# A change to a kernel

A Trainium2 kernel in raw Bass. Each change is traced through the code before it is run; then its result is given, and at the end why.

## The inputs

From the reference program:

~~~python
D_MODEL = 2048
BATCH = 1
SEQ = 256
DEPTH = 2
NORM_EPS = 1e-6
BLOCK = 128
LRU_WIDTH = 1024
LRU_BLOCKS = 8
LRU_BLOCK_DIM = LRU_WIDTH // LRU_BLOCKS
CONV_WIDTH = 4
LRU_C = 8.0
SWA_Q_HEADS = 16
SWA_KV_HEADS = 2
SWA_HEAD_DIM = 64
SWA_GROUP = SWA_Q_HEADS // SWA_KV_HEADS
SWA_WIDTH = SWA_Q_HEADS * SWA_HEAD_DIM
SWA_KV_WIDTH = SWA_KV_HEADS * SWA_HEAD_DIM
WINDOW = 128
EVEN_SPLITS = [LRU_WIDTH, LRU_WIDTH, SWA_WIDTH, SWA_KV_WIDTH, SWA_KV_WIDTH, SWA_WIDTH]
EVEN_IN = sum(EVEN_SPLITS)
EVEN_MIX = LRU_WIDTH + SWA_WIDTH
MLA_HEADS = 8
MLA_Q_RANK = 768
MLA_KV_RANK = 512
MLA_NOPE = 128
MLA_ROPE = 64
MLA_V = 128
MLA_WIDTH = MLA_HEADS * MLA_V
ROPE_THETA = 10000.0
DIFF_HEADS = 8
DIFF_QK = 64
DIFF_V = 2 * DIFF_QK
DIFF_QK_WIDTH = DIFF_HEADS * 2 * DIFF_QK
DIFF_WIDTH = DIFF_HEADS * DIFF_V
DIFF_LAYER_IDX = 1
DIFF_LAMBDA_INIT = 0.8 - 0.6 * math.exp(-0.3 * DIFF_LAYER_IDX)
ODD_IN = sum(ODD_SPLITS)
ODD_MIX = MLA_WIDTH + DIFF_WIDTH
GRID_W = 64
CTX_LEN = 256
def setup_inputs(seed=0):
    out = dict(first_inputs(seed))
    for name, value in second_inputs(seed + 1).items():
        if name != "x":
            out[name + "_2"] = value
    return out
def setup_inputs(seed=0):
    import zlib
    import numpy as np
    out = dict(_drawn_inputs(seed))
    spreads = {}
    factors = {'l0_gate_x_b': 8.0,
     'l0_gate_a_b': 8.0,
     'l0_sinks': 6.919,
     'l1_q_norm': 8.0,
     'l1_kv_norm': 8.0,
     'l1_lambda_q2': 4.414,
     'l1_lambda_k2': 3.03,
     'l1_subln': 4.736,
     'norm_w_2': 4.799,
     'final_norm_w_2': 2.816}
    for name, (base, spread) in spreads.items():
        noise = np.random.default_rng([zlib.crc32(name.encode()), seed]).standard_normal(out[name].shape)
        drawn = base * np.exp(spread * noise) if base else spread * noise
        out[name] = __import__('jax').numpy.asarray(drawn.astype(out[name].dtype))
    for name, factor in factors.items():
        out[name] = (out[name] * factor).astype(out[name].dtype)
    return out
~~~

## The kernel

This version passes the check below. Parts that the changes do not touch are left out, as marked.

~~~python
from contextlib import ExitStack
import numpy as np
import concourse.bass as bass
from concourse import mybir
F32 = mybir.dt.float32
F32R = mybir.dt.float32r
ALU = mybir.AluOpType
ACT = mybir.ActivationFunctionType
AX = mybir.AxisListType.X
ds = bass.ds
P = 128
T = 256
TT = T // P
D = 2048
KT = D // P
EPS = 1e-6
N_PARAM, N_MISC = (7, 7), 7
RING = 4
SLOT = 1152
LRU_W = 1024
SWA_Q, SWA_KV, SWA_D = 1024, 128, 64
C_K = 2 * LRU_W + SWA_Q
C_V = C_K + SWA_KV
C_G = C_V + SWA_KV
Q_RANK, KV_RANK, ROPE_D = 768, 512, 64
CQ_T, CKV_T = Q_RANK // P, KV_RANK // P
C_MG = Q_RANK + KV_RANK + ROPE_D
C_DIFF = C_MG + 1024
MLA_SCALE = float(192) ** -0.5
LAMBDA_INIT = 0.8 - 0.6 * float(np.exp(-0.3))
RET_H = 8
K_SCALE = float(128) ** -0.5
NEG = -1.0e30
STAGES = [("lru", 4, 8), ("kv", 1, 8), ("swa", 4, 8), ("out0", 4, 8),
          ("cq", 3, 8), ("diff", 4, 16), ("mla", 4, 8), ("out1", 4, 8),
          ("ret", 8, 16), ("four", 8, 8), ("out2", 4, 16), ("conv", 16, 16), ("out3", 4, 16)]
DMAS = {"lru": 2, "kv": 5, "swa": 2, "out0": 1, "cq": 1, "diff": 1, "mla": 1, "out1": 1,
        "ret": 2, "four": 2, "out2": 1, "conv": 1, "out3": 1}
COUNT = {s: n for s, n, _ in STAGES}
# ... lines 40 to 45 stand in the diff
for _s, _n, _p in STAGES:
    PIECE0[_s], BANK0[_s], FULL0[_s], LAND0[_s] = _g, _b, _f, _l
    _g, _b, _f = _g + _n * _p, _b + _n * len(BANKS[_s]), _f + _n * FULLS[_s]
    _l += _n * _p // RING * 16 * DMAS[_s]
ADA_RING, ADA_N, ADA_K = 4, 512, D // P
_units = [("swa", i, (0, 1, 5, 6)) for i in range(4)] + [("out0", i, range(8)) for i in (1, 2, 3)]
_units += [("cq", i, range(8)) for i in (1, 2)] + [("diff", i, (0, 1, 2, 3, 4, 9, 10, 11, 12, 13)) for i in range(4)]
_units += [("mla", i, (4, 5, 5, 5, 6, 6, 6, 7)) for i in (1, 2, 3)] + [("out1", 1, range(8))]
ADA_AT, ADA_SUM = {}, {}
_where = [(s, i, p) for s, i, ps in _units for p in ps]
for _n, _at in enumerate(_where):
    ADA_AT[_at] = ADA_AT.get(_at, ()) + (_n,)
_first = [(s, i) for s in ("swa", "out0", "cq", "diff", "mla", "out1") for i in range(COUNT[s])]
for _n in range(8):
    _s, _i, _p = _where[ADA_K * (_n + 1) - 1]
    ADA_SUM[_first[_first.index((_s, _i)) + 1]] = _n
# ... lines 62 to 68 stand in the diff
ADA_B, G_Q, G_KV, G_SUB, C_X = (1, 0), (1, 96), (1, 102), (1, 106), (1, 107)
CONV3_W, C_CTX = (2, 0), (2, 96)
def constants():
    f = np.float32
    ident = np.eye(P, dtype=f)
    i = np.arange(P)[:, None]
    j = np.arange(P)[None, :]
    causal = np.where(j <= i, 0.0, NEG).astype(f)
    before = np.where(j > i, 0.0, NEG).astype(f)
    zero = np.zeros((P, P), f)
    band = np.concatenate([causal, before, causal], 1)
    full = np.concatenate([causal, zero, causal], 1)
    pos = np.arange(T, dtype=f)
    def rotation(half):
        m = np.zeros((P, P), f)
        for d in range(half):
            m[half + d, d] = -1.0
            m[d, half + d] = 1.0
        return m
    def tables(ang):
        c, s = np.cos(ang).astype(f), np.sin(ang).astype(f)
        return np.concatenate([c, c], 0), np.concatenate([s, s], 0)
    freq = (f(10000.0) ** (-np.arange(32, dtype=f) / f(32))).astype(f)
    cos64, sin64 = tables((pos[None, :] * freq[:, None]).astype(f))
    rot = rotation(32)
    rot[64:, 64:] = rot[:64, :64]
    first = np.concatenate([ident, band, full, np.concatenate([cos64, cos64], 0),
                            np.concatenate([sin64, sin64], 0), rot], 1)
    inv = (f(10000.0) ** (-np.arange(32, dtype=f) / f(32))).astype(f)
# ... lines 98 to 114 left out
    return np.ascontiguousarray(first, dtype=f), np.ascontiguousarray(second, dtype=f)
def build(nc, d, out, stop_after=None):
    ctx = ExitStack()
    with ctx:
# ... lines 119 to 195 left out
        PS = ctx.enter_context(nc.psum_tensor("banks", [P, 8, 512], F32))
        def bank(n):
            return PS[:, n, :]
# ... lines 199 to 202 left out
        A, B, C, E0 = 0, 1, 2, 4
# ... lines 204 to 212 left out
        s_free = sem("proj_banks_free")
        s_aw = [sem(f"ada_landed{k}") for k in range(ADA_RING)]
        s_au = sem("ada_piece_used")
        s_aps = sem("ada_cols_in_psum")
# ... lines 217 to 240 left out
        S = {}
        for stage, names in {
            "lru": ("conv", "gates", "gate", "tanh", "sig", "y"),
            "swa": ("gate", "scores", "max", "exp", "prob", "probT", "probT_sb", "o", "y"),
            "cq": ("squares", "sums", "mean", "root", "gained", "hi", "lo"),
            "diff": ("gate", "scores", "max", "exp", "prob", "probT", "probT_sb", "o", "sq", "sum", "mean", "root", "y"),
# ... lines 247 to 255 left out
        last = order if stop_after is None else order[:order.index(stop_after) + 1]
        def wanted(stage):
            return stage in last
        def stage_loop(eng, stage, unit, post, before):
            for first, end in LOOPS.get(stage, [(0, 1), (1, COUNT[stage])]):
# ... lines 261 to 263 left out
                    unit(first, (lambda p: post(p, first - 1)) if first else before, first)
                else:
                    with eng.Fori(first, end) as i:
                        unit(i, lambda p: post(p, i - 1), first)
        def nothing(p):
            pass
        def squeezed(post, i):
            def hook(p):
                post(2 * p, i)
                post(2 * p + 1, i)
            return hook
        def placed(steps):
            def hook(p):
                for step in steps.get(p, ()):
                    step()
            return hook
        NORM_BANKS = {0: 0, 1: 8, 3: 16, 4: 24, 5: 32}
        def ada_steps(stage, first, i, p):
            if (stage, first, p) in ADA_AT:
                return [(a, a % ADA_K) for a in ADA_AT[stage, first, p]]
            if stage == "ret":
                return [(ADA_K * (i + ADA_RET) + q, q) for q in SIXTEENTHS.get(p, ())]
            if stage == "four" and 1 <= first < 5:
                return [(ADA_K * (i - 1 + ADA_FOUR) + q, q) for q in EIGHTHS.get(p, ())]
            if stage == "conv" and 1 <= first < 5:
                return [(ADA_K * (i - 1 + ADA_CONV) + q, q) for q in SIXTEENTHS.get(p, ())]
            return []
        def ada_ring_of(stage):
            return {"ret": ada_ring2, "four": ada_ring3, "conv": ada_ring3}.get(stage, ada_ring)
# ... lines 293 to 299 stand in the diff
                return n + ADA_RET, 4 * n + 48, 7, acc_x2, None, 0, 2
            if stage == "four" and 2 <= first < 6:
                return i - 2 + ADA_FOUR, 4 * (i - 2) + 32, 2, acc_x2, None, 0, 2
            if stage == "conv" and 2 <= first < 6:
                return i - 2 + ADA_CONV, 4 * (i - 2) + 80, 7, acc_x2, None, 0, 2
            return None
        FOURS = [(4 * q, 4) for q in range(4)]
        GROUPS = {"out0": FOURS, "out1": [FOURS[0], FOURS[2], FOURS[3], FOURS[1]]}
        GROUPS["out2"] = GROUPS["out3"] = [(2 * q, 2) for q in range(8)] + [(KT + f, n) for f, n in FOURS]
        MIX0 = {"out0": 0, "out1": 4, "out2": 8, "out3": 20}
        def out_cols(i):
            return i * -512 + (D - 512)
        NORM_OF = {"lru": 0, "cq": 1, "ret": 4, "conv": 5}
        def out_pair(stage, p):
            return (0, 1, 4, 5, 6, 7, 2, 3)[p] if stage == "out1" else p
        @block.sync
        def _(sp):
            for t in range(TT):
                sp.dma_start(x[:, t, :], d["x"][0, t * P:(t + 1) * P, :]).then_inc(s_x[t], 16)
            def two_blocks(t, src):
                return lambda r: r[:, 512 * t:512 * t + 512].rearrange("p (s n) -> p s n", s=2), src
            def sources(stage, i, p):
                if stage == "lru":
                    w = d["l0_w_in"][:, 0:2 * LRU_W].rearrange("(t p) (s n) -> p t s n", p=P, s=2)
                    return [two_blocks(t, w[:, 2 * p + t, :, ds(256 * i, 256)]) for t in range(2)]
                if stage == "kv":
                    w = d["l0_w_in"].rearrange("(t p) n -> p t n", p=P)
                    kk = w[:, 2 * p:2 * p + 2, C_K:C_K + SWA_KV].rearrange("p t (g n) -> p t g n", g=2)
                    def dup(t, n):
# ... lines 329 to 333 left out
                if stage == "swa":
# ... lines 335 to 339 left out
                if stage in ("out0", "out1", "out2", "out3"):
                    name = {"out0": "l0_w_out", "out1": "l1_w_out", "out2": "ev_w_out_2", "out3": "od_w_out_2"}[stage]
# ... lines 342 to 345 left out
                    return [(lambda r: r[:, 0:1024].rearrange("p (t n) -> p t n", t=2),
                             w[:, 2 * out_pair(stage, p):2 * out_pair(stage, p) + 2, ds(out_cols(i), 512)])]
                if stage == "cq":
# ... lines 349 to 352 left out
                if stage == "diff":
# ... lines 354 to 444 left out
        gate_rows = scr_b[:, 2560:4608]
        gate_diag = view(scr_b[:, 0:2048], 16, P)
        out_t = view(scr_b[:, 0:1024], TT, 512)
# ... lines 448 to 455 left out
        def cols(stage, i, p):
            if stage == "mla":
                return 1152 if p >= 6 else 1024
            if stage == "cq" and isinstance(i, int) and i == 2:
                return 640
            return width(stage, i)
        def layouts(stage, i, p):
# ... lines 463 to 470 left out
            if stage == "cq" and isinstance(i, int) and i == 2:
                def part(at, first, width):
                    return (lambda r: r[:, 0:768].rearrange("p (t c) -> p t c", t=2)[:, :, at:at + width],
# ... lines 474 to 476 left out
        def bank_count(stage, i, n):
            return BANK0[stage] + len(BANKS[stage]) * i + n
        def all_left(stage, i):
            return bank_count(stage, i, len(BANKS[stage]))
# ... lines 481 to 490 left out
        def mix_dst(stage, kt):
            if stage == "out0" and kt < 8:
                return cn, kt
            second = stage in ("out2", "out3") and not (isinstance(kt, int) and kt >= KT)
            return (act2, kt) if second else (act, kt % KT)
        @block.gpsimd
        def _(pool):
# ... lines 498 to 514 left out
            if wanted("ret"):
                pool.wait_ge(s_yl, MIX0["out1"] + len(GROUPS["out1"]))
# ... lines 517 to 528 left out
            if wanted("out3"):
                pool.wait_ge(s_yl, MIX0["out3"] + len(GROUPS["out3"]))
                pool.dma_start(gain_bc, d["final_norm_w_2"].partition_broadcast(P)).then_inc(s_gain, 16)
        @block.scalar
        def _(sc):
# ... lines 534 to 569 left out
            def chunk_sums(i):
                for t in range(TT):
                    last = nc.scalar.activation(junk[:, 512 * t:512 * t + 512], x[:, t, ds(out_cols(i), 512)], ACT.Square,
                                                accum_out=parts[:, t, ds(i, 1)])
                return last
            def out_sums(stage):
                def added(i):
                    nc.scalar.drain()
                    if stage in ("out0", "out1"):
                        sc.wait_ge(s_free, all_left(stage, i))
                    else:
                        sc.wait_ge(s_added, (0 if stage == "out2" else COUNT["out2"]) + i + 1)
# ... lines 582 to 589 left out
            def mix(stage, q):
                kt, n = GROUPS[stage][q]
                dst, at = mix_dst(stage, kt)
                copy(dst[:, at:at + n, 0:T], yt[:, kt:kt + n, :]).then_inc(s_yh, 1)
            def mix_pair(i):
                copy(act2[:, ds(2 * i, 2), 0:T], yt[:, ds(2 * i, 2), :]).then_inc(s_yh, 1)
            def lru(p, i):
                s = S["lru"]
                if p == 2:
                    sc.wait_ge(s["y"], i + 1)
                    full(sc, "lru", i, 1)
                    copy(lru_x[:, :, 3:259], halves(bank(A))).then_inc(s_free, 1)
# ... lines 602 to 623 left out
            def kv(p, i=0):
                if p == 2:
                    full(sc, "kv", 0, 2)
                    for h in range(4):
                        last = copy(kT4[:, h, :], halves(bank(A))[:, h // 2, :])
# ... lines 629 to 645 left out
            def swa(p, i):
                s = S["swa"]
                if p == 2:
# ... lines 649 to 651 left out
                    full(sc, "swa", i, 1)
                    copy(swa_q, bank(A), scale=SWA_D ** -0.5).then_inc(s_free, 1)
                    full(sc, "swa", i, 2)
# ... lines 655 to 664 left out
            def cq_evac(i, last):
                full(sc, "cq", i, 1)
                if not last:
                    copy(zc[:, ds(4 * i, 2), :], halves(bank(A))).then_inc(s_free, 1)
                    full(sc, "cq", i, 2)
                    copy(zc[:, ds(4 * i + 2, 2), :], halves(bank(B))).then_inc(s_free, 1)
                else:
                    copy(zc[:, 8:10, :], halves(bank(A))).then_inc(s_free, 1)
                    full(sc, "cq", i, 2)
                    copy(k_raw[:, :], PS[:, B, 0:T]).then_inc(s_free, 1)
            def cq(p, i):
                if p == 2:
                    cq_evac(i, False)
            def cq_end(p, i=2):
                s = S["cq"]
# ... lines 680 to 689 left out
            def diff(p, i):
                s = S["diff"]
                if p == 2:
                    if isinstance(i, int) and i == 0:
                        sc.wait_ge(S["cq"]["lo"], 1)
                    sc.wait_ge(s["y"], i + 1)
                    full(sc, "diff", i, 1)
                    copy(at_q, bank(A), scale=64 ** -0.5).then_inc(s_free, 1)
                    full(sc, "diff", i, 2)
                    copy(at_k, bank(B)).then_inc(s_free, 1)
                    full(sc, "diff", i, 3)
                    copy(at_g, bank(C)).then_inc(s_free, 1)
                    full(sc, "diff", i, 4)
# ... lines 703 to 718 left out
            def mla(p, i):
                s = S["mla"]
                if p == 2:
# ... lines 722 to 725 left out
                    copy(at_q, bank(A), scale=MLA_SCALE).then_inc(s_free, 1)
# ... lines 727 to 736 left out
            def ret(p, i):
                s = S["ret"]
                if p == 2:
                    sc.wait_ge(s["y"], i + 1)
                    full(sc, "ret", i, 1)
                    copy(ret_qk, bank(A)).then_inc(s_free, 1)
# ... lines 743 to 775 left out
            def four(p, i):
                s = S["four"]
                if p == 2:
                    sc.wait_ge(s["y"], i + 1)
                    full(sc, "four", i, 1)
                    copy(four_u, bank(A)).then_inc(s_free, 1)
# ... lines 782 to 791 left out
            def conv(p, i):
                s = S["conv"]
                if p == 2:
                    sc.wait_ge(s["y"], i + 1)
                    full(sc, "conv", i, 1)
                    copy(conv_b, bank(A)).then_inc(s_free, 1)
# ... lines 798 to 803 left out
            def gate_rows_copy(n):
                sc.wait_ge(s_gb, n)
                copy(view(gate_rows, 4, 512), PS[:, 4:8, :]).then_inc(s_gr, 1)
# ... lines 807 to 881 left out
            if wanted("kv"):
                split("kv")(0, lambda p: lru(p, COUNT["lru"] - 1))
                def swa_and_mix(p, i):
                    swa(p, i)
                    if i == 1 and p in (0, 5):
                        sc.wait_ge(S["lru"]["y"], COUNT["lru"] + 1)
                        mix("out0", p // 5)
                stage_loop(sc, "swa", split("swa"), swa_and_mix, kv)
            if wanted("out0"):
                n = COUNT["swa"] - 1
                post0, sums0 = out_sums("out0")
                stage_loop(sc, "out0", split("out0"), post0, placed({
                    2: [step(swa, 2, n), projections_through("out0"), *mixes("out0", 2), step(swa, 4, n)],
                    5: [step(swa, 6, n)],
                    6: [y_ready("swa"), *mixes("out0", 3)]}))
            if wanted("cq"):
                split("cq")(0, placed(after_out(1, sums0)))
                with sc.Fori(1, 2) as i:
                    split("cq")(i, lambda p: cq(p, i - 1))
                split("cq")(2, lambda p: cq(p, 1))
            if wanted("diff"):
                stage_loop(sc, "diff", split("diff"), diff, cq_end)
                def mla_and_mix(p, i):
                    mla(p, i)
                    if i == COUNT["mla"] - 2 and p in (6, 7):
                        sc.wait_ge(s_used, pieces_before("mla", i + 1) + 4)
                        mix("out1", p - 6)
                stage_loop(sc, "mla", split("mla"), mla_and_mix, squeezed(diff, COUNT["diff"] - 1))
            if wanted("out1"):
                n = COUNT["mla"] - 1
                post1, sums1 = out_sums("out1")
                stage_loop(sc, "out1", split("out1"), post1, placed({
                    0: mixes("out1", 2),
                    2: [step(mla, 2, n), step(mla, 4, n)],
                    5: [step(mla, 6, n)],
                    6: [y_ready("mla"), *mixes("out1", 3)]}))
# ... lines 918 to 927 left out
            if wanted("out2"):
                n = COUNT["four"] - 1
                post2, sums2 = out_sums("out2")
                stage_loop(sc, "out2", split("out2"), post2, placed({
                    1: [lambda: mix_pair(KT // 2 - 1), step(four, 2, n)],
                    3: [step(four, 4, n), projections_through("out2"), *mixes("out2", 8, 9)],
                    4: mixes("out2", 10),
                    5: [step(four, 6, n)],
                    7: [y_ready("four"), *mixes("out2", 11)],
# ... lines 937 to 947 left out
            if wanted("out3"):
                n = COUNT["conv"] - 1
                post3, sums3 = out_sums("out3")
                stage_loop(sc, "out3", split("out3"), post3, placed({
                    1: [lambda: mix_pair(KT // 2 - 1)],
                    2: [step(conv, 2, n), projections_through("out3"), *mixes("out3", 8, 9)],
                    4: mixes("out3", 10),
                    7: [y_ready("conv"), *mixes("out3", 11)],
# ... lines 956 to 963 left out
        def _(ve):
# ... lines 965 to 968 left out
            def ada_column(group):
                n, first, bank, _, c, _, _ = group
                ve.wait_ge(s_aps, n + 1)
                r = tt(ada_x[:, ds(first, 4)], PS[:, bank, 500:504], pcol(ADA_B, first, 4), ALU.add)
                if c is not None:
                    r = tt(ada_c[:, ds(first, 4)], PS[:, bank, 504:508], pcol(ADA_B, first, 4), ALU.add)
                r.then_inc(s_acol, 1)
            def ada_step(stage, a, k):
# ... lines 977 to 983 left out
                for c, acc in sums:
# ... lines 985 to 987 left out
                    else:
                        last = stt(acc, w, cond, acc, ALU.mult, ALU.add)
# ... lines 990 to 1007 left out
            def root(k):
                ve.wait_ge(s_n["sum"], SUMS[k] + 1)
                if k in (1, 2, 5, 6):
                    nc.vector.tensor_reduce(stat[:, 0, :], parts[:, :, :], AX, ALU.add)
                    drain()
                ts(stat[:, 1, :], stat[:, 0, :], 1.0 / D, EPS, ALU.mult, ALU.add).then_inc(s_n["mean"], 1)
# ... lines 1014 to 1020 left out
                ts(stat[:, 2, :], stat[:, 2, :], -0.5, 1.5, ALU.mult, ALU.add)
# ... lines 1022 to 1029 left out
            def tiles(k, gain, bias, order):
                buffers, _, roots = norm_scratch(k)
                for n in order:
                    tmp = buffers[:, n % buffers.shape[1], :]
                    ve.wait_ge(s_n["psum"], NORM_BANKS[k] + (7 if n < 7 else 8))
                    for h in range(2):
                        f, dst, src = 2 * n + h, tmp[:, h * T:(h + 1) * T], PS[:, n, h * T:(h + 1) * T]
                        if k == 3:
                            last = ts(dst, src, gain(f), bias(f), ALU.mult, ALU.add)
# ... lines 1039 to 1041 left out
            def lows(k, bias, dst, order):
                buffers = norm_scratch(k)[0]
                for n in order:
# ... lines 1045 to 1049 left out
                    else:
                        for h in range(2):
                            last = stt(dst[:, 2 * n + h, T:2 * T], tmp[:, h * T:(h + 1) * T], bias(2 * n + h),
                                       hi[:, h, :], ALU.add, ALU.subtract)
# ... lines 1054 to 1079 left out
            def mix(stage, q):
                kt, n = GROUPS[stage][q]
                dst, at = mix_dst(stage, kt)
                ve.wait_ge(s_yh, MIX0[stage] + q + 1)
                tt(dst[:, at:at + n, T:2 * T], yt[:, kt:kt + n, :], dst[:, at:at + n, 0:T].bitcast(F32),
# ... lines 1085 to 1089 left out
            def lru(p, i):
                s = S["lru"]
                if p == 2:
                    ve.wait_ge(s_free, bank_count("lru", i, 1))
                    xc = halves(lru_xc)
                    for b in range(2):
                        ts(xc[:, b, :], lru_x[:, b, 3:259], pcol(CONV_W, 24 + 2 * i + b),
                           pcol(CONV_B, 2 * i + b), ALU.mult, ALU.add)
                    for tap in range(3):
                        drain()
                        for b in range(2):
                            last = stt(xc[:, b, :], lru_x[:, b, tap:tap + T], pcol(CONV_W, 8 * tap + 2 * i + b),
                                       xc[:, b, :], ALU.mult, ALU.add)
# ... lines 1103 to 1106 left out
                if p == 5:
                    ve.wait_ge(s["tanh"], i + 1)
                    ts(lru_r, lru_gr, -1.0, 1.0, ALU.mult, ALU.add)
# ... lines 1110 to 1112 left out
                if p == 7:
# ... lines 1114 to 1116 left out
                    stt(lru_gr, lru_gr, 1.0, lru_r, ALU.add, ALU.mult)
# ... lines 1118 to 1120 left out
                    for b in range(2):
                        nc.vector.tensor_tensor_scan(halves(lru_xc)[:, b, :], halves(lru_gr)[:, b, :],
                                                     halves(lru_u)[:, b, :], 0.0, ALU.mult, ALU.add)
# ... lines 1124 to 1127 left out
            def scores_max(s_tile, heads, mask, first_bank, done, sink=None):
                h0, n = heads[0], len(heads)
                v = s_tile.rearrange("p (h c) -> p h c", c=384)[:, h0:h0 + n, :]
                tt(v, PS[:, first_bank + h0:first_bank + h0 + n, 0:384],
                   mask.unsqueeze(1).broadcast_to([P, n, 384]), ALU.add)
# ... lines 1133 to 1155 left out
            def swa(p, i):
                s = S["swa"]
# ... lines 1158 to 1162 left out
                if p == 4:
                    for n in range(2):
                        ve.wait_ge(s["exp"], 2 * i + n + 1)
                        tt(soft[:, 2, 4 * n:4 * n + 4], soft[:, 2, 4 * n:4 * n + 4], soft[:, 3, 4 * n:4 * n + 4], ALU.add)
# ... lines 1167 to 1173 left out
            def cq_end(p, i=2):
                s = S["cq"]
                if p == 6:
                    ve.wait_ge(s["sums"], 1)
                    ts(cq_r[:, 0, :], PS[:, 5, 0:T], 1.0 / Q_RANK, EPS, ALU.mult, ALU.add)
                    ts(cq_r[:, 1, :], PS[:, 7, 0:T], 1.0 / KV_RANK, EPS, ALU.mult, ALU.add).then_inc(s["mean"], 1)
# ... lines 1180 to 1183 left out
                    tt(k_rot[:, :], k_rot[:, :], rot, ALU.add)
# ... lines 1185 to 1196 left out
            def diff(p, i):
                s = S["diff"]
# ... lines 1199 to 1201 left out
                if p == 8:
# ... lines 1203 to 1209 left out
                    tt(v[:, :, 0, :], v[:, :, 0, :], v[:, :, 1, :], ALU.add).then_inc(s["prob"], 1)
                if p == 14:
                    ve.wait_ge(s["sum"], i + 1)
                    ts(dif_r, bank(5), 1.0 / 128, EPS, ALU.mult, ALU.add).then_inc(s["mean"], 1)
# ... lines 1214 to 1221 left out
            def mla(p, i):
                s = S["mla"]
                if p == 2:
# ... lines 1225 to 1228 left out
                    tt(mla_qr, mla_qr, mla_qr0, ALU.add).then_inc(s["rope"], 1)
# ... lines 1230 to 1239 left out
            def ret(p, i):
                s = S["ret"]
                if p == 0:
                    ts(ret_D, rel_up, lg[:, ds(i, 1)], None, ALU.mult)
                    drain()
                    stt(ret_D, rel_dn, lg[:, ds(i + RET_H, 1)], ret_D, ALU.mult, ALU.add).then_inc(s["arg"], 1)
                if p == 4:
# ... lines 1247 to 1250 left out
                    tt(ret_qk, ret_qk, ret_tmp, ALU.add).then_inc(s["rope"], 1)
# ... lines 1252 to 1259 left out
                if p == 9:
                    ve.wait_ge(s["sq"], i + 1)
                    ts(ret_stat[:, 1, :], ret_stat[:, 0, :], 1.0 / T, EPS, ALU.mult, ALU.add).then_inc(s["mean"], 1)
# ... lines 1263 to 1271 left out
            def four(p, i):
                s = S["four"]
                if p == 0:
                    ve.wait_ge(S["ret"]["y"], COUNT["ret"] + 1)
                    ve.wait_ge(s_free, bank_count("four", i, 1))
                    u = halves(four_u)
                    tt(four_e, u[:, :, P:T], u[:, :, P:0:-1], ALU.add)
                    tt(four_o, u[:, :, P:T], u[:, :, P:0:-1], ALU.subtract).then_inc(s["folded"], 1)
                if p == 7:
                    ve.wait_ge(s["o"], i + 1)
                    ve.wait_ge(s["gate"], i + 1)
                    tt(yt[:, ds(2 * i + 16, 2), :], halves(bank(7)), halves(four_g), ALU.mult).then_inc(s["y"], 1)
            def conv(p, i):
                s = S["conv"]
                if p == 3:
                    ve.wait_ge(s_free, all_left("conv", i))
                    rows = "p (b r n) -> p b r n"
                    z, v = conv_z, conv_y.rearrange(rows, b=2, r=4)
                    tt(z[:, :, :, 1:65], conv_c.rearrange(rows, b=2, r=4), conv_x.rearrange(rows, b=2, r=4),
                       ALU.mult)
                    drain()
                    for tap in (1, 0, 2):
                        for b in range(2):
                            w = pcol(CONV3_W, 32 * tap + 2 * i + b)
                            zs = z[:, b, :, tap:tap + 64]
                            if tap == 1:
                                ts(v[:, b, :, :], zs, w, None, ALU.mult)
                            else:
                                stt(v[:, b, :, :], zs, w, v[:, b, :, :], ALU.mult, ALU.add)
                        drain()
                    tt(conv_y, conv_y, conv_b, ALU.mult)
                    drain()
                    tt(yt[:, ds(2 * i, 2), :], halves(conv_y), halves(conv_g), ALU.mult).then_inc(s["y"], 1)
            def out_of(stage):
                def add(p, i):
                    if p != 2:
                        return
                    if stage in ("out0", "out1"):
# ... lines 1310 to 1321 stand in the diff
                    tt(xs, xs, out_t, ALU.add).then_inc(s_added, 1)
                    if stage == "out3":
                        drain()
                        ve.wait_ge(s_gain, 32)
                        tt(gained[:, :, ds(out_cols(i), 512)], xs,
                           gain_bc[:, ds(out_cols(i), 512)].unsqueeze(1).broadcast_to([P, TT, 512]), ALU.mult)
                return add
            def gate_diags(n, first):
                for q in range(16):
                    ts(gate_diag[:, q, :], ident[:, :], ada_x[:, first + q:first + q + 1], None, ALU.mult)\
                        .then_inc(s_gd, 1)
            def mod_gain(k, norm_col, scale):
                stt(modc[:, k, :], scale, 1.0, norm_col, ALU.add, ALU.mult)
                drain()
            for stage in ("lru", "swa", "diff", "ret", "four", "conv"):
                ve.sem_inc(S[stage]["y"], 1)
            def none(p, i):
                pass
            def step(post, n, i):
                return lambda: post(n, i)
            def mixes(stage, *groups):
                return [lambda q=q: mix(stage, q) for q in groups]
            def lambda_sums():
                ve.wait_ge(s_misc, 16 * N_MISC)
                for n in range(2):
                    prod = lam_rows[:, 2 * n, :]
                    tt(prod, prod, lam_rows[:, 2 * n + 1, :], ALU.mult)
                drain()
                for n in range(2):
                    last = nc.vector.tensor_reduce(nlam[:, n:n + 1], lam_rows[:, 2 * n, :], AX, ALU.add)
# ... lines 1352 to 1358 left out
            def parameters():
# ... lines 1360 to 1363 left out
                ts(z, e, 2.0, None, ALU.add)
                drain()
                ts(nlam[:, 0:1], nlam[:, 0:1], -LAMBDA_INIT, None, ALU.add)
# ... lines 1367 to 1373 left out
                for k in range(15, 1, -2):
                    drain()
                    stt(acc, acc, 1.0 / k, z2, ALU.add, ALU.mult)
                drain()
                stt(acc, acc, 1.0, z, ALU.add, ALU.mult)
# ... lines 1379 to 1382 left out
                tt(acc, acc, e, ALU.add)
# ... lines 1384 to 1392 left out
            def second_norm():
                add0(2, COUNT["out0"] - 1)
# ... lines 1395 to 1399 left out
            def second_block():
                add1(2, COUNT["out1"] - 1)
# ... lines 1402 to 1424 left out
            def last_block():
                add2(2, COUNT["out2"] - 1)
# ... lines 1427 to 1446 left out
            if wanted("kv"):
                split("kv")(0, lambda p: lru(p, COUNT["lru"] - 1))
                def swa_and_mix(p, i):
                    swa(p, i)
                    if i == 1 and p in (1, 6):
                        mix("out0", p // 6)
                stage_loop(ve, "swa", split("swa"), swa_and_mix, kv)
            if wanted("out0"):
                n = COUNT["swa"] - 1
                add0 = out_of("out0")
                stage_loop(ve, "out0", split("out0"), add0, placed({
                    2: [step(swa, 3, n), *mixes("out0", 2), step(swa, 4, n)],
                    6: [step(swa, 7, n), *mixes("out0", 3)]}))
            if wanted("cq"):
                split("cq")(0, placed(norm_steps(second_norm, *norm1)))
                split("cq")(1, nothing, 1)
                split("cq")(2, nothing, 2)
            if wanted("diff"):
                stage_loop(ve, "diff", split("diff"), diff, cq_end)
                def diff_end(p):
                    squeezed(diff, COUNT["diff"] - 1)(p)
                    if p == PIECES["mla"] - 1:
                        drain().then_inc(S["mla"]["y"], 1)
                def mla_and_mix(p, i):
                    if i == COUNT["mla"] - 2 and p in (6, 7):
                        mix("out1", p - 6)
                    mla(p, i)
                stage_loop(ve, "mla", split("mla"), mla_and_mix, diff_end)
            if wanted("out1"):
                n = COUNT["mla"] - 1
                add1 = out_of("out1")
                stage_loop(ve, "out1", split("out1"), add1, placed({
                    0: mixes("out1", 2),
                    2: [step(mla, 2, n), step(mla, 3, n), step(mla, 4, n)],
                    6: [step(mla, 7, n), *mixes("out1", 3)]}))
# ... lines 1482 to 1484 left out
            if wanted("four"):
                def four_and_mix(p, i):
                    four(p, i)
                    if p == 5:
                        mix_pair("out2", i)
                stage_loop(ve, "four", split("four"), four_and_mix, squeezed(ret, COUNT["ret"] - 1))
            if wanted("out2"):
                add2 = out_of("out2")
                stage_loop(ve, "out2", split("out2"), add2, placed({
                    0: [step(four, 0, COUNT["four"] - 1)],
                    1: [lambda: mix_pair("out2", KT // 2 - 1)],
                    3: mixes("out2", 8, 9),
                    4: mixes("out2", 10),
                    7: [step(four, 7, COUNT["four"] - 1), *mixes("out2", 11)],
                    9: [lambda: gate_diags(1, 32)]}))
            if wanted("conv"):
                def conv_and_mix(p, i):
                    conv(p, i)
                    if p == 8:
                        mix_pair("out3", i - 8)
                split("conv")(0, placed({**norm_steps(last_block, *norm5), 8: [clear_borders]}))
                for first, end in LOOPS["conv"][1:]:
                    with ve.Fori(first, end) as i:
                        split("conv")(i, lambda p: (conv_and_mix if first >= 9 else conv)(p, i - 1), first)
            if wanted("out3"):
                add3 = out_of("out3")
                stage_loop(ve, "out3", split("out3"), add3, placed({
                    1: [lambda: mix_pair("out3", KT // 2 - 1)],
                    2: [step(conv, 3, COUNT["conv"] - 1), *mixes("out3", 8, 9)],
                    4: mixes("out3", 10),
                    7: mixes("out3", 11),
                    9: [lambda: gate_diags(2, 80)]}))
                add3(2, COUNT["out3"] - 1)
                root(6)
                drain().then_inc(s_inv, 1)
                for h in range(2):
                    half = slice(h * D // 2, (h + 1) * D // 2)
                    ts(x[:, 1, half], gained[:, 1, half], stat[:, 3, 1:2], None, ALU.mult).then_inc(s_second, 1)
        @block.tensor
        def _(te):
            mm = nc.tensor.matmul
            def features(out, slot, c, a, kt, start, stop):
                hi, lo = w_hi[:, slot, c:c + P], w_lo[:, slot, c:c + P]
                mm(out, hi, a[:, kt, 0:T], start=start, stop=False, skip_group_check=True)
                mm(out, hi, a[:, kt, T:2 * T], start=False, stop=False, skip_group_check=True)
                return mm(out, lo, a[:, kt, 0:T], start=False, stop=stop, skip_group_check=True)
            def tokens(out, slot, c, n, a, kt, t, start, stop):
                return tokens_of(out, w_hi[:, slot, c:c + n], w_lo[:, slot, c:c + n], a, kt, t, start, stop)
            def tokens_of(out, hi, lo, a, kt, t, start, stop):
                ah, al = a[:, kt, t * P:(t + 1) * P], a[:, kt, T + t * P:T + (t + 1) * P]
                mm(out, ah, hi, start=start, stop=False, skip_group_check=True)
                mm(out, ah, lo, start=False, stop=False, skip_group_check=True)
# ... lines 1537 to 1542 stand in the diff
                    te.wait_ge(s_n["tile"], NORM_BANKS[NORM_OF[stage]] + BANKS[stage][n - 1] + 1)
            def half(b, n):
                return PS[:, b, n * T:(n + 1) * T]
            def project(stage, i, p):
                slot = p % RING
                first, last = p == 0, p == PIECES[stage] - 1
                def filled(r):
                    return r.then_inc(s_full, 1)
                if stage in ("lru", "swa", "cq", "four"):
                    partial = stage == "cq" and isinstance(i, int) and i == 2
                    n = 384 if partial else 512
                    for q in range(4 if not partial else 3):
                        if first and q % 2 == 0:
                            enter(stage, i, 1 + q // 2)
                        out = PS[:, A + q // 2, (q % 2) * T:(q % 2 + 1) * T]
                        for t in range(2):
                            r = features(out, slot, t * n + q * P, act, 2 * p + t,
                                         first and t == 0 and q % 2 == 0, last and t == 1)
                        if last and q == 1:
                            filled(r)
                    return r
                if stage == "kv":
                    if first:
                        enter(stage, i, 2)
                    for t in range(2):
                        st, sp_ = first and t == 0, last and t == 1
                        for q in range(2):
                            r = features(half(A, q), slot, t * 384 + q * P, act, 2 * p + t, st and q == 0, sp_)
                        if sp_:
                            filled(r)
                        for k in range(TT):
                            r = tokens(PS[:, B, k * P:(k + 1) * P], slot, t * 384 + 256, P, act, 2 * p + t, k,
                                       st and k == 0, sp_)
                    return r
                if stage in GROUPS:
                    for k in range(TT):
                        if first:
# ... lines 1580 to 1586 stand in the diff
                if stage == "diff":
                    for b, c in ((A, 0), (B, 256), (C, 768)):
                        if first:
                            enter(stage, i, 1 + b)
                        for q in range(2):
                            r = features(half(b, q), slot, c + q * P, act, p, first and q == 0, last)
                        if last:
                            filled(r)
                    if first:
                        enter(stage, i, 4)
                    for k in range(TT):
                        r = tokens(half(3, k), slot, 512, 256, act, p, k, first and k == 0, last)
                    return r
                if stage == "mla":
                    if p < 4:
                        if first:
                            enter(stage, i, 1)
                        for t in range(4):
                            for q in range(2):
                                r = features(half(C, q), slot, t * 256 + q * P, act, 4 * p + t,
                                             first and t == 0 and q == 0, p == 3 and t == 3)
                        return r
                    if p < 6:
                        if p == 4:
                            enter(stage, i, 5)
                        for t in range(2):
                            kt = CQ_T + 2 * (p - 4) + t
                            st, sp_ = p == 4 and t == 0, p == 5 and t == 1
                            for h in range(2):
                                r = features(half(B, h), slot, t * 512 + h * 256, cn, kt, st and h == 0, sp_)
                            hi, lo = (w[:, slot, t * 512:(t + 1) * 512].rearrange("p (h n) -> p h n", h=2)[:, :, P:2 * P]
                                      for w in (w_hi, w_lo))
                            for k in range(TT):
                                r = tokens_of(half(3, k), hi, lo, cn, kt, k, st and k == 0, sp_)
                        return r
                    for t in range(3):
                        kt = 3 * (p - 6) + t
                        st, sp_ = p == 6 and t == 0, p == 7 and t == 2
                        for h in range(2):
                            r = features(half(A, h), slot, t * 384 + h * P, cn, kt, st and h == 0, sp_)
                        r = features(half(4, 0), slot, t * 384 + 2 * P, cn, kt, st, sp_)
                    return r
                if stage == "ret":
                    def two(b, c, n):
                        if first:
                            enter(stage, i, n)
                        for q in range(2):
                            r = features(half(b, q), slot, c + q * P, act, p, first and q == 0, last)
                        return r
                    r = two(A, 0, 1)
                    if last:
                        filled(r)
                    for k in range(TT):
                        if first:
                            enter(stage, i, 2 + k)
                        r = tokens(bank((C, B)[k]), slot, 256, 512, act, p, k, first, last)
                        if last:
                            filled(r)
                    for k in range(TT):
                        if first:
                            enter(stage, i, 4 + k)
                        r = tokens(PS[:, 3 + k, 0:384], slot, 128, 384, act2, p, k, first, last)
# ... lines 1649 to 1651 left out
                for b in range(4):
                    if first:
                        enter(stage, i, 1 + b)
                    for q in range(2):
                        r = features(half(b, q), slot, 256 * b + q * P, act, p, first and q == 0, last)
# ... lines 1657 to 1659 left out
            def ada_sums(group):
                n, _, bank, x_sum, c_sum, _, _ = group
                te.wait_ge(s_au, ADA_K * (n + 1))
                for c, acc in enumerate((x_sum, c_sum) if c_sum is not None else (x_sum,)):
                    for b in range(4):
                        at = 500 + 4 * c + b
                        last = mm(PS[:, bank, at:at + 1], acc[:, b * P:(b + 1) * P], ones[:, 0:1], start=True, stop=True,
# ... lines 1667 to 1680 left out
            def norm(k, src, first, others):
                diag = norm_scratch(k)[1]
                def pair(b):
                    if k == 4:
                        te.wait_ge(s_n["tile"], NORM_BANKS[3] + b + 1)
                    for f in (2 * b, 2 * b + 1):
                        for t in range(TT):
                            c = (f % 2) * T + t * P
                            dst, tokens = PS[:, b, c:c + P], src[:, t, f * P:(f + 1) * P]
                            if k == 3:
                                r = mm(dst, tokens, diag[:, t, :], start=True, stop=True, skip_group_check=True)
                            else:
                                r = nc.tensor.transpose(dst, tokens, ident[:, :])
# ... lines 1694 to 1714 left out
            def inputs_ready(stage, p):
                if stage in GROUPS:
                    tiles = [2 * out_pair(stage, p), 2 * out_pair(stage, p) + 1]
                    for q, (kt, n) in enumerate(GROUPS[stage]):
                        if tiles[0] == kt:
# ... lines 1720 to 1723 left out
                if p == 0 and stage == "cq":
# ... lines 1725 to 1757 left out
            def swa(p, i):
                s = S["swa"]
                if p == 0:
                    te.wait_ge(s_free, bank_count("swa", i, 1))
# ... lines 1762 to 1778 left out
            def cq_end(p, i=2):
                s = S["cq"]
# ... lines 1781 to 1790 left out
            def diff(p, i):
                s = S["diff"]
                q, k = halves(at_q), halves(at_k)
                if p == 1:
                    te.wait_ge(s_free, all_left("diff", i))
# ... lines 1796 to 1813 left out
            def mla(p, i):
# ... lines 1815 to 1817 left out
                if p == 0:
                    te.wait_ge(s_free, bank_count("mla", i, 2))
# ... lines 1820 to 1822 left out
                if p == 1:
                    te.wait_ge(s_free, bank_count("mla", i, 4))
# ... lines 1825 to 1845 left out
            def ret(p, i):
# ... lines 1847 to 1864 left out
                if p == 7:
# ... lines 1866 to 1869 left out
                    for t in range(TT):
                        at = slice(t * P, (t + 1) * P)
                        terms = [(sd[:, j, at], ret_vg[:, j, 0:T]) for j in range(TT)]
                        terms += [(xi[:, n, at], ret_S[:, n * T:(n + 1) * T]) for n in range(2)]
# ... lines 1874 to 1935 left out
            if wanted("kv"):
                run("kv")(0, lambda p: lru(p, COUNT["lru"] - 1))
                stage_loop(te, "swa", run("swa"), swa, kv)
            if wanted("out0"):
                n = COUNT["swa"] - 1
                swa(0, n)
                stage_loop(te, "out0", run("out0"), none, placed({2: [step(swa, 4, n)], 4: [step(swa, 6, n)]}))
            if wanted("cq"):
                def first_columns():
                    te.wait_ge(s_free, all_left("out0", 2))
                    te.wait_ge(s_acol, 2)
                norm(1, x, first_columns, lambda: te.wait_ge(s_free, BANK0["cq"]))
                run("cq")(0, nothing, 0)
                run("cq")(1, nothing, 1)
                run("cq")(2, nothing, 2)
            if wanted("diff"):
                stage_loop(te, "diff", run("diff"), diff, cq_end)
                stage_loop(te, "mla", run("mla"), mla, squeezed(diff, COUNT["diff"] - 1))
            if wanted("out1"):
# ... lines 1955 to 1958 left out
                stage_loop(te, "out1", run("out1"), none, placed({2: [step(mla, 4, n)], 4: [step(mla, 6, n)]}))
            if wanted("ret"):
# ... lines 1961 to 1965 left out
                norm(3, ctx_sb, context, lambda: te.wait_ge(s_free, BANK0["ret"]))
# ... lines 1967 to 1970 left out
            if wanted("out2"):
                n = COUNT["four"] - 1
                stage_loop(te, "out2", run("out2"), none, placed({
                    1: [step(four, 1, n)], 3: [step(four, 3, n)], 5: [step(four, 5, n)],
                    11: [lambda: gates_rows(1)]}))
            if wanted("conv"):
                def first_columns():
                    te.wait_ge(s_added, COUNT["out2"] - 1)
                    te.wait_ge(s_gr, 1)
                    te.wait_ge(s_acol, ADA_CONV)
                norm(5, x, first_columns, lambda: te.wait_ge(s_added, COUNT["out2"]))
                stage_loop(te, "conv", run("conv"), none, nothing)
            if wanted("out3"):
                stage_loop(te, "out3", run("out3"), none, placed({11: [lambda: gates_rows(2)]}))
# ... lines 1985 to 2001 left out
~~~

## The check

Each version is built for the chip and then run in the instruction-level simulator with its race detector on. The run must end, and the outputs must be finite and agree with the reference within bounds. A version can fail by a data race, a semaphore race, a deadlock, NaN or inf, wrong values, a read of memory that it has not written, or a refusal by the build. The simulator fills memory that was never written with NaN and refuses most reads of bytes that still belong to an earlier tile. The race detector takes semaphore waits and drains, with what follows from them, as order. Queue order serves between TensorE's matmuls and transposes, except in the row-tile case below; on another engine it does not order a compute instruction's write after an earlier compute instruction's read, whatever the distance. It also counts as data races, when nothing orders them, two engines on one PSUM bank and 32-partition quadrant, reads included; two matmuls from different row tiles of one tiling mode into one bank and quadrant; and two Pool instructions in which different Q7 cores both read or both write the same 16 partitions, the cores being counted from each operand's start partition. A wait on an engine's compute instruction covers its earlier compute instructions. Most reads of SBUF or PSUM bytes last written under another tensor's name are refused, padding included.

## Change 1, to the kernel above

~~~diff
--- before.py
+++ after.py
@@ -40,6 +40,7 @@
 PIECES = {s: p for s, _, p in STAGES}
 BANKS = {"diff": (0, 1, 2, 3), "mla": (2, 4, 0, 1, 3), "ret": (0, 2, 1, 3, 4), "conv": (0, 1, 2, 3)}
 BANKS = {s: BANKS.get(s, (0, 1)) for s, _, _ in STAGES}
+OUT_BANKS = {"out0": ((2, 3), (0, 1)), "out1": ((2, 3), (0, 1)), "out2": ((2, 3), (0, 1)), "out3": ((0, 1), (2, 3))}
 FULLS = {s: 0 if s == "mla" else len(b) - 1 for s, b in BANKS.items()}
 PIECE0, BANK0, FULL0, LAND0 = {}, {}, {}, {}
 _g = _b = _f = _l = 0
@@ -62,7 +63,8 @@
 SIXTEENTHS = {2: (0,), 3: (1, 2), 4: (3,), 5: (4, 5), **{p: (p,) for p in range(6, 16)}}
 EIGHTHS = {2: (0, 1), 3: (2, 3, 4), 4: (5, 6, 7), 5: (8, 9, 10), 6: (11, 12, 13), 7: (14, 15)}
 ADA_RET, ADA_FOUR, ADA_CONV, ADA_END = 8, 16, 20, 24
-LOOPS = {s: [(i, i + 1) for i in range(COUNT[s])] for s in ("swa", "out0", "cq", "diff", "mla", "out1", "four")}
+LOOPS = {s: [(i, i + 1) for i in range(COUNT[s])] for s in ("swa", "out0", "cq", "diff", "mla", "out1", "four",
+                                                                "out2", "out3")}
 LOOPS["conv"] = [(0, 1), (1, 2), (2, 5), (5, 6), (6, 9), (9, 16)]
 G_L0, G_L1, G_MOD, CONV_W, CONV_B, GX_B, GA_B, LAM = (
     (0, 0), (0, 16), (0, 32), (0, 64), (0, 96), (0, 104), (0, 112), (0, 120))
@@ -293,7 +295,7 @@
         def ada_group(stage, first, i):
             if (stage, first) in ADA_SUM:
                 n = ADA_SUM[stage, first]
-                at = (7, 10, 13) if stage == "diff" else (7, 5, 7) if stage == "mla" else (2, 3, 6)
+                at = (7, 10, 13) if stage == "diff" else (2, 3, 6) if stage == "cq" else (7, 5, 7)
                 return n, 4 * n, at[0], acc_x[:, n % 2, :], acc_c[:, n % 2, :], at[1], at[2]
             if stage == "ret" and first > 0 or stage == "four" and first == 0:
                 n = i - 1 if stage == "ret" else COUNT["ret"] - 1
@@ -1310,12 +1312,12 @@
                         for t in range(TT):
                             full(ve, stage, i, t + 1)
                             xs = x[:, t, ds(out_cols(i), 512)]
-                            tt(xs, xs, bank(A + t), ALU.add).then_inc(s_free, 1)
+                            tt(xs, xs, bank(OUT_BANKS[stage][i % 2][t]), ALU.add).then_inc(s_free, 1)
                         return
                     ve.wait_ge(s_gr, 1 if stage == "out2" else 2)
                     for t in range(TT):
                         full(ve, stage, i, t + 1)
-                        tt(out_t[:, t, :], bank(A + t), gate_rows[:, ds(out_cols(i), 512)], ALU.mult)\
+                        tt(out_t[:, t, :], bank(OUT_BANKS[stage][i % 2][t]), gate_rows[:, ds(out_cols(i), 512)], ALU.mult)\
                             .then_inc(s_free, 1)
                     drain()
                     xs = x[:, :, ds(out_cols(i), 512)]
@@ -1537,6 +1539,10 @@
                 return mm(out, al, hi, start=False, stop=stop, skip_group_check=True)
             def enter(stage, i, n):
                 v = bank_count(stage, i - 1, n) if not isinstance(i, int) or i > 0 else BANK0[stage]
+                if stage in OUT_BANKS:
+                    first = {"out0": BANK0["swa"], "out1": BANK0["out1"], "out2": BANK0["four"],
+                             "out3": bank_count("conv", COUNT["conv"] - 1, n)}
+                    v = first[stage] if i == 0 else BANK0[stage] if i == 1 else bank_count(stage, i - 2, n)
                 if not isinstance(v, int) or v > 0:
                     te.wait_ge(s_free, v)
                 if isinstance(i, int) and i == 0 and stage in NORM_OF:
@@ -1580,7 +1586,8 @@
                             enter(stage, i, 1 + k)
                         for t in range(2):
                             a, kt = mix_dst(stage, 2 * out_pair(stage, p) + t)
-                            r = tokens(bank(A + k), slot, t * 512, 512, a, kt, k, first and t == 0, last and t == 1)
+                            r = tokens(bank(OUT_BANKS[stage][i % 2][k]), slot, t * 512, 512, a, kt, k,
+                                       first and t == 0, last and t == 1)
                         if last and k < TT - 1:
                             filled(r)
                     return r
~~~

### Trace

1. The hunks in order.
 - `OUT_BANKS` is new: out0, out1 and out2 use banks (2,3) on even units and (0,1) on odd; out3 is the reverse.
 - `LOOPS` gains "out2" and "out3", so all their units have python indices.
 - `ada_group`: for swa, out0 and out1 the sums move from bank 2, pieces 3 and 6, to bank 7, pieces 5 and 7. cq, diff and mla keep theirs.
 - `out_of`: both vector reads take the bank from `OUT_BANKS`.
 - `enter`: new `s_free` thresholds for the out stages.
 - `project`: the out matmuls write the alternating bank.

2. Constants. Summing `len(BANKS)` times units gives `BANK0`: lru 0, kv 8, swa 10, out0 18, cq 26, diff 32, mla 48, out1 68, ret 76, four 116, out2 132, conv 140, out3 204, end 212. Increments per unit do not change: two per out unit.

3. Is `i % 2` legal everywhere? out0 and out1 were already unrolled, and out2 and out3 now are. The trailing calls `add0(2, COUNT["out0"] - 1)` and `add3(2, COUNT["out3"] - 1)` pass integers. `out_cols(i)` and `ds(i,1)` take integers, as out0 and out1 show. Writer and reader use the same expression: out0 unit 0 has k=0 to bank 2 and t=0 from bank 2, k=1 to bank 3 and t=1 from bank 3. They agree.

4. Thresholds of out0.
 - Unit 0 waits for 10, meaning kv is evacuated; its banks 2 and 3 are not swa projection banks.
 - Unit 1 writes banks 0 and 1 and waits for 18, both of swa unit 3's copies.
 - Unit 2 waits for 19 and 20, unit 0's adds out of banks 2 and 3.
 - Unit 3 waits for 21 and 22, unit 1's adds out of banks 0 and 1.
 
 Each reuse waits on the reader of exactly that bank.

5. Could vector's increment 19 arrive before scalar's 17 and 18, making 18 ambiguous? Vector waits on `full(ve, "out0", 0, 1)`, raised at piece 7 of unit 0. Before it, TensorE runs `step(swa, 4, n)` at piece 2 and `step(swa, 6, n)` at piece 4. The latter's stage consumes scalar's `probT_sb`; scalar issues that in swa step 4 or later, after `copy(swa_q, ...)` and the next projection copy of step 2. The exact wait line is omitted, but the semaphore names give this chain. A wait on a scalar compute instruction covers its earlier compute instructions, so 17 and 18 come first.

6. out1: unit 0 and unit 1 both wait for 68, all mla projection banks left, including 0 to 3. Units 2 and 3 wait for 69/70 and 71/72. Unit 0's wait is the value used before, so no new dependency can deadlock.

7. out2: unit 0 waits for 116, so ret's banks 2 and 3 are free. Bank 2 also received ada sums in four units 2 to 5; vector reads the last at piece 2 of unit 5. Vector's later `folded` for units 6 and 7 orders that read before TensorE's four steps; the one for unit 6 precedes out2. Unit 1 waits for 132. Unit 7's four steps under out2 unit 0 (pieces 1, 3, 5) end in bank 7, read by `halves(bank(7))`; their intermediate banks are in omitted lines. Bank 2 was free there while ada used it; bank 3 cannot be checked.

8. out3: unit 0 writes banks 0 and 1 and waits `bank_count("conv", 15, n)`, 201 and 202; conv evacuates in bank order 0,1,2,3. Unit 1 writes banks 2 and 3 and waits for 204. Can 205 come before 203? Vector's `conv(3, 15)` waits `all_left("conv", 15)` = 204 earlier on the same queue than out3's adds. No. Scalar's `step(conv, 2, n)` at piece 2 supplies 201; before the change TensorE at piece 0 waited for 204 from the same step, so the wait is only weaker.

9. The norm after each stage rewrites all eight banks. `first_columns` of norm 1 waits `all_left("out0", 2)` = 24; it can then process x columns from units 0 to 2, 512 to 2047, tiles 4 to 15, banks 2 to 7. Unit 3 must therefore live in banks 0 and 1, and since 3 is odd it does. Unit 2's banks 2 and 3 are covered by 24. Norm 5 is the same: `s_added` at 3 for the first columns, 4 for the others. After out3 no printed transpose follows, so unit 3 in (2,3) harms nothing.

10. Ada groups. Piece counts are swa 16, out0 24, cq 16, diff 40, mla 24, out1 8, total 128. Sums fall at (out0,0), (out0,3), (cq,2), (diff,1), (diff,3), (mla,0), (mla,3), (out1,2). Bank 7 is new for (out0,0), (out0,3) and (out1,2). Leaving bank 2 would have put the sums and their clear inside the accumulating group of unit 0 or 2; the move avoids that. cq projects into 0 and 1, so bank 2 stays valid there.

11. Is bank 7 free at (out0,3)? No attention is open. The vector read at piece 7 precedes norm 1 through `te.wait_ge(s_acol, 2)`: n=0 and n=1 give two increments. At (out1,2), `s_au` at 128 comes from vector steps in unit 1, after the mla read at unit 0 piece 6. The vector read at piece 7 precedes its adds of unit 2, which norm's waits after out1 must cover for x.

12. Is bank 7 free at (out0,0), pieces 5 to 7? swa unit 3's TensorE steps are at pieces 2 and 4, before piece 5; vector's `swa(7, n)` reads the result at piece 6. If that result sat in bank 7, the sum would collide with it. The swa bank lines are omitted. The mla schedule puts a sum in bank 7 at piece 5, then mla step 6 output, then the column read at 7, so mla's output cannot be in columns 500 to 503 of bank 7. That suggests but does not prove the same for swa. The Trainium skill's PSUM page counts accesses of two engines to one bank and quadrant at once as a collision, so disjoint columns would not save it.

13. Do swa's step 4 and 6 results touch banks 2 or 3, which unit 0 now holds? Earlier the ada sum held bank 2 from piece 3 to 6, across swa step 6 at piece 4, so bank 2 was not the output. Bank 3 is unseen. diff, with projections in 0 to 3, has its attention work above bank 3, and `scores_max` shares the code.

14. Weighing. Counts, parity with the norms, reader and writer banks, and semaphore order all close. No printed line shows a fault; a hidden bank conflict would be a data race. The forecast is a pass.

Verdict before the run: it passes the check (chance of passing: 77 in 100).

### Result

The version passed the check. It also gave the right result on a Trainium2 chip.

## Why change 1 passed

A near version failed with a data race:

~~~text
PsumBankConflict: PSUM bank conflict (core 0): DVE READ(banks) and the earlier PE WRITE(banks) both use PSUM bank 2, partitions 0-31, and nothing orders them: the earlier instruction is PE instruction #1983 and engine DVE is only synchronized with PE instructions through #1977.
Prior Instruction I-11049 :  PE Matmult out=[dt.float32@banks_set+1024:[[4096, 128], [1, 512]]] in=[dt.float32r@w_hi_set+1664:[[4608, 128], [1, 512]], dt.float32r@act_hl_set+5888:[[8192, 128], [1, 128]]] start_tensor_calc=False stop_tensor_calc=False tile_size=(128, 128) tile_position=(0, 0) 
[cut]
~~~

From that version to this one:

~~~diff
--- before.py
+++ after.py
@@ -296,5 +296,5 @@
             if (stage, first) in ADA_SUM:
                 n = ADA_SUM[stage, first]
-                at = (7, 10, 13) if stage == "diff" else (7, 5, 7) if stage == "mla" else (2, 3, 6)
+                at = (7, 10, 13) if stage == "diff" else (2, 3, 6) if stage == "cq" else (7, 5, 7)
                 return n, 4 * n, at[0], acc_x[:, n % 2, :], acc_c[:, n % 2, :], at[1], at[2]
             if stage == "ret" and first > 0 or stage == "four" and first == 0:
~~~

The easiest break is the ada sum. Out0 and out1 even units now accumulate in banks 2 and 3, and `mm(PS[:, bank, at:at + 1], ...)` plus the vector read of `PS[:, bank, 500:504]` used bank 2 at pieces 3 and 6. The sums for (out0, 0) and (out1, 2) fall in even units. The line that keeps it right is `(2, 3, 6) if stage == "cq" else (7, 5, 7)`: cq projects into banks 0 and 1, and every other such group uses bank 7.

The near version lacks only that line. Its matmul writes `banks_set+1024`, which is bank 2. `w_hi_set+1664` is slot 1, column 512, and `act_hl_set+5888` is feature tile 11, low half. Together they fit out0 piece 5, k=0, in an even unit. The DVE read is likely the (out0, 0) column read at piece 6, synchronized only through PE #1977 while the projection's #1983 used the bank. The conflict rule comes from the message and the PSUM page, which counts different columns of one bank and quadrant too. By the same page, the sums' `start=True` would also have cleared the group's written bits, so partial sums would be lost.

Bank reuse is kept by `bank_count(stage, i - 2, n)`.

The trace in hindsight. The forecast was right. Step 10 decided it: it saw that bank 2 would put the sums and their clear inside the group of unit 0 or 2. It named the clear, not the vector read against the projection that the near run reported. The recounts of `BANK0`, of the 128 ada entries and of the thresholds 19 to 22, 69 to 72 and 201, 202, 204 hold.

Step 12 says "columns 500 to 503"; with `acc_c` the mla group also writes and reads 504 to 507, so the range is 500 to 507.

Steps 5, 7, 8, 12 and 13 leaned on left-out lines for the swa, four and conv work. The pass settles for the simulator that their banks do not clash with bank 7 or with banks 2 and 3.

To carry over. When an accumulating output is moved to alternating PSUM banks, list every small side result parked in those banks, with the pieces at which it is written and read, and check it against the units that now own the bank.
